# A change to a kernel

A Trainium2 kernel in Tile for eight cores. Each change is traced through the code before it is run; then its result is given, and at the end why.

## The inputs

From the reference program:

~~~python
D_MODEL = 2048
BATCH = 1
SEQ = 256
DEPTH = 1
DEC_BATCH = 1
DEC_SEQ = 512
PAST_LEN = 128
H_A = 8
DK_A = 128
DV_A = 128
W_A = H_A * DV_A
CONV_DIM = 2 * H_A * DK_A + H_A * DV_A
KCONV = 5
CHUNK = 64
H_B = 8
Q_LORA = 1536
KV_LORA = 512
D_NOPE = 128
D_ROPE = 64
DV_B = 128
W_B = H_B * DV_B
Q_BLOCK = 128
ROPE_THETA = 10000.0
EPS = 1e-6
IN_SPLITS = (CONV_DIM, W_A, H_A, H_A, H_A, H_A, Q_LORA, KV_LORA, D_ROPE, W_B, D_MODEL, D_MODEL)
N_IN = sum(IN_SPLITS)
kernel_name = 'hybrid_gdn_mla_gated_encoder'
_drawn_inputs = setup_float32
def setup_float32(seed: int = 0) -> dict:
    key = jax.random.key(0)
    ks = jax.random.split(key, 24)
    nrm = lambda k, shape, fan: jax.random.normal(k, shape, jnp.float32) * (fan ** -0.5)
    gain = lambda k, shape: 1.0 + 0.02 * jax.random.normal(k, shape, jnp.float32)
    def dt_bias(k):
        dt = jnp.exp(jax.random.uniform(k, (DEPTH, H_A), jnp.float32) * (math.log(0.1) - math.log(0.001)) + math.log(0.001))
        return dt + jnp.log(-jnp.expm1(-dt))
    def a_log(k):
        return jnp.log(jax.random.uniform(k, (DEPTH, H_A), jnp.float32, 1.0, 16.0))
    return {
        'x_prompt': jax.random.normal(ks[0], (BATCH, SEQ, D_MODEL), jnp.float32),
        'x_sample': jax.random.normal(ks[1], (DEC_BATCH, DEC_SEQ, D_MODEL), jnp.float32),
        'norm_in': gain(ks[2], (DEPTH, D_MODEL)),
        'w_in': nrm(ks[3], (DEPTH, D_MODEL, N_IN), D_MODEL),
        'conv_w': nrm(ks[4], (DEPTH, KCONV, CONV_DIM), KCONV),
        'a_log_f': a_log(ks[5]),
        'dt_bias_f': dt_bias(ks[6]),
        'a_log_b': a_log(ks[7]),
        'dt_bias_b': dt_bias(ks[8]),
        'o_norm_a': gain(ks[9], (DEPTH, DV_A)),
        'q_a_norm': gain(ks[10], (DEPTH, Q_LORA)),
        'w_q_b': nrm(ks[11], (DEPTH, Q_LORA, H_B * (D_NOPE + D_ROPE)), Q_LORA),
        'kv_a_norm': gain(ks[12], (DEPTH, KV_LORA)),
        'w_kv_b': nrm(ks[13], (DEPTH, KV_LORA, H_B * (D_NOPE + DV_B)), KV_LORA),
        'w_pa': nrm(ks[14], (DEPTH, W_A, D_MODEL), W_A),
        'w_pb': nrm(ks[15], (DEPTH, W_B, D_MODEL), W_B),
        'w_out': nrm(ks[16], (DEPTH, D_MODEL, D_MODEL), D_MODEL),
        'norm_f': gain(ks[17], (D_MODEL,)),
    }
def setup_float32(seed=0):
    import zlib
    import numpy as np
    out = dict(_drawn_inputs(seed))
    spreads = {}
    factors = {'norm_in': 5.514, 'o_norm_a': 28.193, 'q_a_norm': 8.0, 'kv_a_norm': 8.0, 'norm_f': 7.974}
    for name, (base, spread) in spreads.items():
        noise = np.random.default_rng([zlib.crc32(name.encode()), seed]).standard_normal(out[name].shape)
        drawn = base * np.exp(spread * noise) if base else spread * noise
        out[name] = __import__('jax').numpy.asarray(drawn.astype(out[name].dtype))
    for name, factor in factors.items():
        out[name] = (out[name] * factor).astype(out[name].dtype)
    return out
def setup_inputs():
    return {k: jnp.asarray(v).astype(jnp.bfloat16) for k, v in setup_float32(0).items()}
~~~

## The kernel

This version passes the check below. Parts that the changes do not touch are left out, as marked.

~~~python
from contextlib import ExitStack
import ml_dtypes
import numpy as np
from concourse import bass, mybir
from concourse.libnrt import PhysicalAddress, get_dma_mask_from_physical, logical_to_physical_core_id
BF = mybir.dt.bfloat16
F32 = mybir.dt.float32
AF = mybir.ActivationFunctionType
ALU = mybir.AluOpType
AX = mybir.AxisListType.X
ET = mybir.EngineType
GROUP = [list(range(8))]
EPS = 1e-6
NT = 6
ALL = ("core_a", "core_b", "hbm")
SEGS = ((0, 256), (256, 512))
def input_shard_spec():
    return {
        "w_q_b": (None, None, ALL),
        "w_kv_b": (None, None, ALL),
        "w_pa": (None, None, ALL),
        "w_pb": (None, None, ALL),
# ... lines 23 to 35 left out
        same = (j // (2 * b)) == (c // (2 * b))
# ... lines 37 to 45 left out
def kernel(tc, ins, outs):
    nc = tc.nc
    with ExitStack() as es:
        pid = nc.partition_id()
        R = es.enter_context(tc.sbuf_pool(name="R", bufs=1))
        C = es.enter_context(tc.sbuf_pool(name="c", bufs=1))
        W = es.enter_context(tc.sbuf_pool(name="wk", bufs=1))
        RO = es.enter_context(tc.sbuf_pool(name="rot", bufs=2))
        PS = es.enter_context(tc.psum_pool(name="ps", bufs=3))
        es.enter_context(tc.manual_schedule(engines={ET.PE, ET.Activation, ET.DVE, ET.SP}))
        _body(tc, nc, ins, outs, pid, R, C, W, RO, PS)
def _body(tc, nc, ins, outs, pid, R, C, W, RO, PS):
# ... lines 58 to 65 left out
    V, S, G, T, SY = nc.vector, nc.scalar, nc.gpsimd, nc.tensor, nc.sync
    K = 1024
    def psum(tag, shape, dt=F32, bufs=3):
        return PS.tile(shape, dt, tag=tag, name=tag, bufs=bufs)
    zer = C.tile([128, 512], BF, name="zer")
    G.memset(zer[:], 0.0)
    xs = R.tile([96, 2048], BF, offset=68 * K, name="xs")
    SY.dma_start(out=xs[0:32, :], in_=ins["x_prompt"][0, bass.ds(pid * 32, 32), :])
    SY.dma_start(out=xs[32:96, :], in_=ins["x_sample"][0, bass.ds(pid * 64, 64), :])
    cbt = C.tile([128, 128 + 1792 + 512], BF, name="cbt")
    SY.dma_start(out=cbt[:, 0:128], in_=cb_d[:, 0:128])
    ginb = C.tile([128, 16], BF, name="ginb")
    SY.dma_start(out=ginb[:], in_=ins["norm_in"].rearrange("o (k p) -> p (o k)", p=128))
    ident = cbt[:, 0:128]
    lv = cbt[:, 128:1920].rearrange("p (l d c) -> p l d c", l=7, d=2)
    trib = cbt[:, 1920:2176].rearrange("p (d c) -> p d c", d=2)
    mneg = cbt[:, 2176:2432].rearrange("p (d c) -> p d c", d=2)
    gin = C.tile([128, 16], F32, name="gin")
    def load_w(slot, off, cols=128):
        wt = R.tile([128, 16, cols], BF, offset=(24 + 4 * slot) * K, name=f"w{off}")
        SY.dma_start(out=wt[:], in_=w_in[:, bass.ds(pid * cols + off, cols)].rearrange("(k p) c -> p k c", p=128))
        return wt
    O_A, O_Q, O_R, O_GA, O_GB, O_MA, O_MB = 4096, 4128, 6176, 3072, 6240, 7264, 9312
    wk = load_w(0, 1024)
    ones = C.tile([128, 128], BF, name="ones")
    G.memset(ones[:], 1.0)
    onesf = C.tile([128, 128], F32, name="onesf")
# ... lines 93 to 95 left out
    for s in range(3):
        rw = [R.tile([128, n + 4], BF, offset=108 * K + s * 1600 + sg * 544, name=f"raw{s}{sg}") for sg, (_, n) in enumerate(SEGS)]
        for sg, (_, n) in enumerate(SEGS):
            G.memset(rw[sg][:, 0:2], 0.0)
            G.memset(rw[sg][:, n + 2:n + 4], 0.0)
        raws.append(rw)
    xg = [R.tile([128, 8, 4, 96], BF, offset=6 * K * j, name=f"xg{j}") for j in range(4)]
    ss = C.tile([96, 2], F32, name="ss")
    rs = C.tile([96, 1], F32, name="rs")
    def xn(sg, k):
        return xg[k // 4][:, :, k % 4, 0:32] if sg == 0 else xg[k // 4][:, :, k % 4, 32:96]
    mhalf = C.tile([128, 16], F32, name="mhalf")
    G.memset(mhalf[:], -0.5)
    def rsqrt(out, in_, bias):
        if bias:
            G.tensor_scalar(out=out, in0=in_, scalar1=bias, scalar2=1.0, op0=ALU.add, op1=ALU.mult)
            in_ = out
        n = int(np.prod(out.shape[1:]))
        mh = mhalf[0:out.shape[0], 0:n]
        if len(out.shape) == 3:
            mh = mh.rearrange("p (a b) -> p a b", a=out.shape[1])
        G.tensor_tensor(out=out, in0=in_, in1=mh, op=ALU.pow)
    R2048 = float(np.sqrt(2048.0))
    warm = C.tile([128, 1], F32, name="warm")
    S.activation(out=warm[:], in_=zer[:, 0:1], func=AF.Exp)
    junk = [R.tile([96, 1024], BF, offset=(60 + 2 * j) * K, name=f"junk{j}") for j in range(2)]
    S.activation(out=junk[0][:], in_=xs[:, 0:1024], func=AF.Square, scale=1.0 / R2048, accum_out=ss[:, 0:1])
    V.tensor_tensor_reduce(out=junk[1][:], in0=xs[:, 1024:2048], in1=xs[:, 1024:2048], scale=1.0 / 2048, scalar=0.0,
                           op0=ALU.mult, op1=ALU.add, accum_out=ss[:, 1:2])
    V.scalar_tensor_tensor(out=rs[:], in0=ss[:, 0:1], scalar=EPS, in1=ss[:, 1:2], op0=ALU.add, op1=ALU.add)
    rsqrt(rs[:], rs[:], 0.0)
    V.tensor_copy(out=gin[:], in_=ginb[:])
    xsend = [R.tile([128, 4, 96], BF, offset=64 * K + 768 * j, name=f"xsend{j}") for j in range(4)]
    with tc.collective(replica_groups=GROUP, shared_outs=[x[:] for x in xg], sems=4) as cc:
        def xscale(j):
            V.tensor_scalar(out=xs[:, j * 512:(j + 1) * 512], in0=xs[:, j * 512:(j + 1) * 512], scalar1=rs[:], scalar2=None, op0=ALU.mult)
        pts = {}
        def xtr(j):
            pts[j] = psum("gd", [128, 4, 96], BF)
            for kk in range(4):
                T.transpose(pts[j][:, kk, :], xs[:, (4 * j + kk) * 128:(4 * j + kk + 1) * 128], ident[0:96, 0:96])
# ... lines 137 to 139 left out
        for j in range(4):
# ... lines 141 to 143 left out
            for kk in range(2):
                k = 4 * j + kk
                S.activation(out=xsend[j][:, kk, :], in_=pt[:, kk, :], func=AF.Copy, scale=gin[:, k:k + 1])
            V.tensor_tensor(out=xsend[j][:, 2:4, :], in0=pt[:, 2:4, :],
                            in1=gin[:, 4 * j + 2:4 * j + 4].unsqueeze(2).broadcast_to((128, 2, 96)), op=ALU.mult)
            if j < 2:
                xscale(j + 2)
            if j == 3:
                gate = R.tile([128, 2], BF, offset=28 * K, name="gate")
                V.tensor_copy(out=gate[:], in_=xsend[3][:, 2, 0:2])
            inc = cc.remote_dma_broadcast_einops(xg[j][:].rearrange("p r k t -> p r (k t)"), xsend[j][:].rearrange("p k t -> p (k t)"),
                                                 remote_sem=cc.sems[j], repeat="R p f -> S p R f")
            cc.wait_inc(cc.sems[j], inc, acquire=[xg[j][:]])
    wq_a = R.tile([128, 16, 128], BF, offset=28 * K, name="wq_a")
    for h in range(2):
        SY.dma_start(out=wq_a[:, 8 * h:8 * h + 8, :],
                     in_=w_in[h * 1024:h * 1024 + 1024, bass.ds(pid * 128, 128)].rearrange("(k p) c -> p k c", p=128))
    cw = C.tile([128, 3, 5], BF, name="cw")
    cwf = C.tile([128, 3, 5], F32, name="cwf")
    for s in (1, 0, 2):
        SY.dma_start(out=cw[:, s, :], in_=ins["conv_w"][0][:, bass.ds(pid * 128 + s * 1024, 128)].rearrange("k c -> c k"))
    wabr = C.tile([128, 16, 96], BF, name="wabr")
    SY.dma_start(out=wabr[:, :, 0:64], in_=w_in[:, O_R:O_R + 64].rearrange("(k p) c -> p k c", p=128))
    SY.dma_start(out=wabr[:, :, 64:96], in_=w_in[:, O_A:O_A + 32].rearrange("(k p) c -> p k c", p=128))
    wv = load_w(2, 2048)
    wlat = load_w(3, O_Q, 256)
    SY.dma_start(out=cbt[:, 128:], in_=cb_d[:, 128:])
    cft = C.tile([128, 640], F32, name="cft")
    SY.dma_start(out=cft[:], in_=cf_d[:, :])
    tri = cft[:, 0:256].rearrange("p (d c) -> p d c", d=2)
    cs = cft[:, 256:640].rearrange("p (a t c) -> p a t c", a=2, t=NT)
    hp = C.tile([128, 4], F32, name="hp")
    hpb = C.tile([128, 4], BF, name="hpb")
    for n, k in enumerate(("a_log_f", "a_log_b", "dt_bias_f", "dt_bias_b")):
        SY.dma_start(out=hpb[:, n:n + 1], in_=ins[k].broadcast_to((128, 1)))
    onab = C.tile([128, 1], BF, name="onab")
    SY.dma_start(out=onab[:], in_=ins["o_norm_a"].rearrange("o p -> p o"))
    lgain = C.tile([128, 16], BF, name="lgain")
    SY.dma_start(out=lgain[:, 0:12], in_=ins["q_a_norm"].rearrange("o (k p) -> p (o k)", p=128))
    SY.dma_start(out=lgain[:, 12:16], in_=ins["kv_a_norm"].rearrange("o (k p) -> p (o k)", p=128))
    lg2 = C.tile([128, 2], F32, name="lg2")
    def project(wt, evac, c0=0, segs=(0, 1)):
        for sg in segs:
            n = SEGS[sg][1]
            pp = psum("acc", [128, n])
            for k in range(16):
                T.matmul(pp[:], lhsT=wt[:, k, c0:c0 + 128], rhs=xn(sg, k), start=(k == 0), stop=(k == 15))
                if k % 4 == 3:
                    if k == 15:
                        evac(pp, sg)
                    yield 4 * n / 1950.0
    def run(gen):
        for _ in gen:
            pass
    chan = [W.tile([128, 768], BF, name=f"ch{s}") for s in range(3)]
    caccs = {}
    def ev_conv(s):
        def ev(pp, sg):
            t0, n = SEGS[sg]
            raw = raws[s][sg]
            S.activation(out=raw[:, 2:n + 2], in_=pp[:], func=AF.Copy)
            if sg == 0:
                caccs[s] = R.tile([128, 768], F32, offset=(105 if s == 0 else 102) * K, name=f"cacc{s}")
            acc = caccs[s]
            V.tensor_scalar(out=acc[:, t0:t0 + n], in0=raw[:, 0:n], scalar1=cwf[:, s, 0:1], scalar2=None, op0=ALU.mult)
            for k in range(1, 5):
                V.scalar_tensor_tensor(out=acc[:, t0:t0 + n], in0=raw[:, k:k + n], scalar=cwf[:, s, k:k + 1],
                                       in1=acc[:, t0:t0 + n], op0=ALU.mult, op1=ALU.add)
        return ev
    def silu(s):
        acc = caccs[s]
        th = RO.tile([128, 768], BF, name="th", bufs=1)
        S.activation(out=th[:], in_=acc[:], func=AF.Tanh, scale=0.5)
        V.scalar_tensor_tensor(out=chan[s][:], in0=th[:], scalar=1.0, in1=acc[:], op0=ALU.add, op1=ALU.mult)
    ktok = W.tile([128, NT, 128], BF, name="ktok")
    qtok = W.tile([128, NT, 128], BF, name="qtok")
    vtok = W.tile([128, NT, 128], BF, name="vtok")
    kT = W.tile([128, 768], BF, name="kT")
    qT = W.tile([128, 768], BF, name="qT")
    def l2_a(s):
        sq = RO.tile([128, 768], BF, name="sq")
        V.tensor_tensor(out=sq[:], in0=chan[s][:], in1=chan[s][:], op=ALU.mult)
        return sq
    def l2_b(s, sq):
        pp = psum("gd", [128, NT])
        for t in range(NT):
            T.matmul(pp[:, t:t + 1], lhsT=sq[:, t * 128:(t + 1) * 128], rhs=ones[:, 0:1], start=True, stop=True)
        nss = W.tile([128, NT], F32, name=f"nss{s}")
        nrs = W.tile([128, NT], F32, name=f"nrs{s}")
        m = 128.0 if s == 0 else 1.0
        V.tensor_scalar(out=nss[:], in0=pp[:], scalar1=m, scalar2=4 * EPS * m, op0=ALU.mult, op1=ALU.add)
        rsqrt(nrs[:], nss[:], 0.0)
        pt = psum("gd", [128, NT, 128], BF)
        for t in range(NT):
            T.transpose(pt[:, t, :], chan[s][:, t * 128:(t + 1) * 128], ident)
        return pt, nrs
    def l2_c(s, pt, nrs):
        V.tensor_tensor(out=(qtok, ktok)[s][:], in0=pt[:], in1=nrs[:].unsqueeze(2).broadcast_to((128, NT, 128)), op=ALU.mult)
    def l2_d(s):
        src, dst = (qtok, ktok)[s], (qT, kT)[s]
        pt = psum("gd", [128, 768], BF)
        for t in range(NT):
            T.transpose(pt[:, t * 128:(t + 1) * 128], src[:, t, :], ident)
        S.activation(out=dst[:], in_=pt[:], func=AF.Copy)
    acc4 = {sg: psum("acc", [128, n]) for sg, (_, n) in enumerate(SEGS)}
    V.tensor_copy(out=cwf[:], in_=cw[:])
    for j in range(4):
# ... lines 251 to 255 left out
    LW = 2 * 768 + 24
    lat_t = {}
    sg_t = [W.tile([128, 768], BF, name=f"sg{i}") for i in range(2)]
    gm = [W.tile([128, 768], BF, name=f"gm{m}") for m in range(4)]
    tail = {}
    def allgather(dst, src, pat="R p f -> S p R f"):
        with tc.collective(replica_groups=GROUP, shared_outs=[dst], sems=1) as cc:
            (recv,) = cc.sems
            inc = cc.remote_dma_broadcast_einops(dst, src, remote_sem=recv, repeat=pat)
            cc.wait_inc(recv, inc, acquire=[dst])
    def f_lat():
        lsendf = R.tile([128, LW // 2], F32, offset=96 * K, name="lsend")
        lsend = lsendf[:].bitcast(BF)
        sqs = [RO.tile([128, 768], BF, name="sq") for m in range(2)]
        for m in range(2):
            def ev(pp, sg, m=m):
                t0, n = SEGS[sg]
                V.tensor_scalar(out=lsend[:, m * 768 + t0:m * 768 + t0 + n], in0=pp[:], scalar1=lg2[:, m:m + 1], scalar2=None, op0=ALU.mult)
                S.activation(out=sqs[m][:, t0:t0 + n], in_=pp[:], func=AF.Square)
            yield from project(wlat, ev, c0=m * 128)
        yield 0.5
        st = psum("acc", [128, NT, 2])
# ... lines 278 to 280 left out
        V.tensor_copy(out=lsendf[:, 768:LW // 2], in_=st[:].rearrange("p t m -> p (t m)"))
        latgf = R.tile([128, 8, LW // 2], F32, offset=56 * K, name="latg")
# ... lines 283 to 286 left out
    def f_gates():
        wgm.append(load_w(2, O_MB, 256))
        for i, wt in enumerate((wga, wgb)):
            def ev(pp, sg, i=i):
                t0, n = SEGS[sg]
                th = RO.tile([128, 512], BF, name="thg")
                S.activation(out=th[:, 0:n], in_=pp[:], func=AF.Tanh, scale=0.5)
                V.scalar_tensor_tensor(out=sg_t[i][:, t0:t0 + n], in0=th[:, 0:n], scalar=1.0, in1=pp[:], op0=ALU.add, op1=ALU.mult)
            yield from project(wt, ev)
            if i == 0:
                V.tensor_scalar(out=sg_t[0][:], in0=sg_t[0][:], scalar1=ona[:], scalar2=None, op0=ALU.mult)
    def f_gm():
        wgm.append(load_w(0, O_MA, 256))
        for m in range(4):
            def ev(pp, sg, m=m):
                t0, n = SEGS[sg]
                S.activation(out=gm[m][:, t0:t0 + n], in_=pp[:], func=AF.Tanh, scale=0.5)
                V.tensor_scalar(out=gm[m][:, t0:t0 + n], in0=gm[m][:, t0:t0 + n], scalar1=0.5, scalar2=0.5, op0=ALU.mult, op1=ALU.add)
            yield from project(wgm[m // 2], ev, c0=(m % 2) * 128)
    att = {}
    def att_head():
# ... lines 308 to 310 left out
        lss = W.tile([128, 2, NT], F32, name="lss")
        l2 = W.tile([128, 2, 12], F32, name="l2")
        V.tensor_reduce(out=l2[:, 0, :], in_=lst[:, 0:6, :].rearrange("p r f -> p f r"), axis=AX, op=ALU.add)
        V.tensor_reduce(out=l2[:, 1, :], in_=lst[:, 6:8, :].rearrange("p r f -> p f r"), axis=AX, op=ALU.add)
        V.tensor_reduce(out=lss[:].rearrange("p a t -> p (a t)"), in_=l2[:].rearrange("p a (t m) -> p (a t) m", m=2), axis=AX, op=ALU.add)
        lrs = W.tile([128, 2, NT], F32, name="lrs")
        V.tensor_scalar(out=lss[:, 0, :], in0=lss[:, 0, :], scalar1=1.0 / 1536, scalar2=None, op0=ALU.mult)
        V.tensor_scalar(out=lss[:, 1, :], in0=lss[:, 1, :], scalar1=1.0 / 512, scalar2=None, op0=ALU.mult)
        rsqrt(lrs[:], lss[:], EPS)
        att["lrs"], att["latg"] = lrs, latg
    def f_proj():
        lrs, latg = att["lrs"], att["latg"]
        def lat(j, t):
            return latg[:, j // 2, (j % 2) * 768 + t * 128:(j % 2) * 768 + (t + 1) * 128]
        qt = R.tile([128, NT, 256], BF, offset=87 * K, name="qt")
        kt = R.tile([128, NT, 256], BF, offset=90 * K, name="kt")
        vt = R.tile([128, NT, 128], BF, offset=93 * K, name="vt")
        G.memset(qt[:, :, 192:256], 0.0)
        G.memset(kt[:, :, 192:256], 0.0)
        qpe = R.tile([128, NT, 64], F32, offset=96768, name="qpe")
        for t in range(NT):
            pk = psum("acc", [128, 256])
            for j in range(4):
                T.matmul(pk[:], lhsT=lat(12 + j, t), rhs=wkv[:, j, :], start=(j == 0), stop=(j == 3))
            S.activation(out=kt[:, t, 0:128], in_=pk[:, 0:128], func=AF.Copy, scale=lrs[:, 1, t:t + 1])
            V.tensor_scalar(out=vt[:, t, :], in0=pk[:, 128:256], scalar1=lrs[:, 1, t:t + 1], scalar2=None, op0=ALU.mult)
            yield 0.55
            pq = psum("acc", [128, 192])
            for j in range(12):
                T.matmul(pq[:], lhsT=lat(j, t), rhs=wq[:, j, :], start=(j == 0), stop=(j == 11))
                if j == 5:
                    yield 0.6
            S.activation(out=qt[:, t, 0:128], in_=pq[:, 0:128], func=AF.Copy, scale=lrs[:, 0, t:t + 1])
            V.tensor_scalar(out=qpe[:, t, :], in0=pq[:, 128:192], scalar1=lrs[:, 0, t:t + 1], scalar2=None, op0=ALU.mult)
            yield 0.6
        wp = {}
        for nm in ("w_pb", "w_pa"):
            wp[nm] = R.tile([128, 8, 256], BF, offset=(56 + 4 * len(wp)) * K, name=nm)
            SY.dma_start(out=wp[nm][:], in_=ins[nm][0].rearrange("(k p) c -> p k c", p=128))
        wo = R.tile([128, 16, 256], BF, offset=64 * K, name="wo")
        SY.dma_start(out=wo[:], in_=ins["w_out"][0].rearrange("(k p) c -> p k c", p=128))
        gf = W.tile([128, 256], BF, name="gf")
        SY.dma_start(out=gf[:], in_=ins["norm_f"].rearrange("(o c) -> o c", o=1).broadcast_to((128, 256)))
        tail.update(wp=wp, wo=wo, gf=gf)
        yield 0.01
        for src, dst in ((abr[:, :, 0:64], kt), (qpe, qt)):
            t1, t2 = src[:, :, 0:32], src[:, :, 32:64]
            a = RO.tile([128, NT, 32], F32, name="ra", bufs=1)
            b = RO.tile([128, NT, 32], F32, name="rb", bufs=1)
            G.tensor_tensor(out=a[:], in0=t1, in1=cs[:, 0], op=ALU.mult)
            G.tensor_tensor(out=b[:], in0=t2, in1=cs[:, 1], op=ALU.mult)
            G.tensor_tensor(out=dst[:, :, 128:160], in0=a[:], in1=b[:], op=ALU.subtract)
            a2 = RO.tile([128, NT, 32], F32, name="ra2", bufs=1)
            b2 = RO.tile([128, NT, 32], F32, name="rb2", bufs=1)
            e2 = G if dst is kt else V
            e2.tensor_tensor(out=a2[:], in0=t1, in1=cs[:, 1], op=ALU.mult)
            e2.tensor_tensor(out=b2[:], in0=t2, in1=cs[:, 0], op=ALU.mult)
            e2.tensor_tensor(out=dst[:, :, 160:192], in0=a2[:], in1=b2[:], op=ALU.add)
        tr = {}
        for n, (nm, src, c0) in enumerate((("k", kt, 0), ("kp", kt, 128), ("q", qt, 0), ("qp", qt, 128))):
            pt = psum("acc", [128, 768], BF)
            for t in range(NT):
                T.transpose(pt[:, t * 128:(t + 1) * 128], src[:, t, c0:c0 + 128], ident)
            dst = R.tile([128, 768], BF, offset=96 * K + 1536 * n, name=f"T{nm}")
            if n % 2 == 0:
                V.tensor_copy(out=dst[:], in_=pt[:])
            else:
                S.activation(out=dst[:], in_=pt[:], func=AF.Copy)
            tr[nm] = dst
            yield 0.45
        att.update(tr=tr, vt=vt)
    def f_soft():
        tr, vt = att["tr"], att["vt"]
        ob = W.tile([128, 768], BF, name="ob")
        sc = float(192 ** -0.5)
        st = {}
        def scores(t):
            k0, nk = (0, 2) if t < 2 else (2, 4)
            ksl = slice(k0 * 128, (k0 + nk) * 128)
            qsl = slice(t * 128, (t + 1) * 128)
# ... lines 391 to 393 left out
            mx = RO.tile([128, 1], F32, name="mx")
            V.reduce_max(out=mx[:], in_=pp[:], axis=AX)
            V.tensor_scalar(out=mx[:], in0=mx[:], scalar1=-sc, scalar2=None, op0=ALU.mult)
            pb = RO.tile([128, 512], BF, name="pb")
            sm = RO.tile([128, 1], F32, name="sm")
            S.activation(out=pb[:, 0:nk * 128], in_=pp[:], func=AF.Exp, scale=sc, bias=mx[:], accum_out=sm[:])
            V.reciprocal(out=sm[:], in_=sm[:])
            V.tensor_scalar(out=pb[:, 0:nk * 128], in0=pb[:, 0:nk * 128], scalar1=sm[:], scalar2=None, op0=ALU.mult)
            st[t] = (k0, nk, pb)
        def ptrans(t):
            k0, nk, pb = st[t]
            pt = psum("acc", [128, nk * 128], BF)
            for k in range(nk):
                T.transpose(pt[:, k * 128:(k + 1) * 128], pb[:, k * 128:(k + 1) * 128], ident)
            pT = RO.tile([128, 512], BF, name="pT")
            S.activation(out=pT[:, 0:nk * 128], in_=pt[:], func=AF.Copy)
            st[t] = (k0, nk, pT)
        def pv(t):
            k0, nk, pT = st[t]
            qsl = slice(t * 128, (t + 1) * 128)
            po = psum("acc", [128, 128])
            for k in range(nk):
                T.matmul(po[:], lhsT=vt[:, k0 + k, :], rhs=pT[:, k * 128:(k + 1) * 128], start=(k == 0), stop=(k == nk - 1))
            V.scalar_tensor_tensor(out=ob[:, qsl], in0=po[:], scalar=0.5, in1=sg_t[1][:, qsl], op0=ALU.mult, op1=ALU.mult)
# ... lines 418 to 427 left out
        obg = R.tile([128, 8, 768], BF, offset=80 * K + 512, name="obg")
        allgather(obg[:], ob[:])
        tail["obg"] = obg
    def f_mix(a, m, ratio):
        debt = 0.0
        for c in a:
            yield c
            debt += c * ratio
            while debt > 0:
                c = next(m, None)
                if c is None:
                    break
                debt -= c
                yield c
    def chain():
        yield from f_lat()
        yield from f_gates()
        att_head()
        g = f_gm()
        for _ in range(3):
            yield next(g)
        yield from f_mix(f_proj(), g, 0.15)
        yield from f_mix(f_soft(), g, 1.5)
        yield from g
    filler = chain()
    fstate = [0.0]
    def fill(us):
        fstate[0] += us
        while fstate[0] > 0:
            c = next(filler, None)
            if c is None:
                fstate[0] = 0.0
                return
            fstate[0] -= c
    wga = load_w(0, O_GA)
    def stepped(gen, at):
        for i, _ in enumerate(gen):
            if i in at:
                at[i]()
    sq, nt = {}, {}
    def silu_sq(s):
        silu(s)
        sq[s] = l2_a(s)
    asend = R.tile([96, 100], F32, offset=72 * K, name="asend")
    G.memset(asend[:, 64:68], 0.0)
    def abr_own():
        pp = psum("acc", [96, 96])
        for k in range(16):
            T.matmul(pp[:], lhsT=xsend[k // 4][:, k % 4, :], rhs=wabr[:, k, :], start=(k == 0), stop=(k == 15))
        S.activation(out=asend[:, 0:64], in_=pp[:, 0:64], func=AF.Copy)
        S.activation(out=asend[:, 68:100], in_=pp[:, 64:96], func=AF.Copy)
    stepped(project(wq_a, ev_conv(0)), {5: lambda: silu_sq(1), 6: abr_own})
    araw = R.tile([96, 8, 100], F32, offset=73 * K, name="araw")
    allgather(araw[:], asend[:])
    G.tensor_copy(out=araw[:, :, 64:68], in_=araw[:, :, 68:100].rearrange("p r (f h) -> p r f h", f=4)[:, :, :, bass.ds(pidg, 1)].rearrange("p r f o -> p r (f o)"))
    abr = W.tile([128, NT, 68], F32, name="abr")
    for a in range(4):
        SY.dma_start(out=abr[32 * a:32 * a + 32, 0:2, :], in_=araw[0:32, a:8:4, 0:68])
    for a in range(2):
        SY.dma_start(out=abr[64 * a:64 * a + 64, 2:6, :], in_=araw[32:96, a:8:2, 0:68])
    stepped(project(wv, ev_conv(2)), {6: lambda: nt.update(k=l2_b(1, sq[1])), 7: lambda: silu_sq(0)})
    V.tensor_copy(out=lg2[:], in_=lgain[:, bass.ds(pid * 2, 2)])
    fill(1.6)
    l2_c(1, *nt["k"])
    wgb = load_w(1, O_GB)
    wq = R.tile([128, 12, 192], BF, offset=80 * K + 512, name="wq")
    SY.dma_start(out=wq[:], in_=ins["w_q_b"][0].rearrange("(k p) c -> p k c", p=128))
    wkv = R.tile([128, 4, 256], BF, offset=85 * K, name="wkv")
    SY.dma_start(out=wkv[:], in_=ins["w_kv_b"][0].rearrange("(k p) c -> p k c", p=128))
    V.tensor_copy(out=hp[:], in_=hpb[:])
    ona = C.tile([128, 1], F32, name="ona")
    V.tensor_scalar(out=ona[:], in0=onab[:], scalar1=0.5, scalar2=None, op0=ALU.mult)
    fill(3.5)
    nt["q"] = l2_b(0, sq[0])
    l2_d(1)
    beta = W.tile([128, 2, NT], F32, name="beta")
    S.activation(out=beta[:], in_=abr[:, :, 66:68].rearrange("p t d -> p d t"), func=AF.Tanh, scale=0.5)
    V.tensor_scalar(out=beta[:], in0=beta[:], scalar1=0.5, scalar2=0.5, op0=ALU.mult, op1=ALU.add)
    xgt = W.tile([128, 2, NT], F32, name="xgt")
    sp = W.tile([128, 2, NT], F32, name="sp")
    for d in range(2):
        V.tensor_scalar(out=xgt[:, d, :], in0=abr[:, :, 64 + d], scalar1=hp[:, 2 + d:3 + d], scalar2=None, op0=ALU.add)
    nal = W.tile([128, 2], F32, name="nal")
    S.activation(out=nal[:], in_=hp[:, 0:2], func=AF.Exp)
    S.activation(out=sp[:], in_=xgt[:], func=AF.Abs)
    S.activation(out=sp[:], in_=sp[:], func=AF.Exp, scale=-1.0)
    S.activation(out=sp[:], in_=sp[:], func=AF.Ln, bias=1.0)
    fill(3.0)
    l2_c(0, *nt["q"])
    V.scalar_tensor_tensor(out=xgt[:], in0=xgt[:], scalar=0.0, in1=sp[:], op0=ALU.max, op1=ALU.add)
    g = W.tile([128, 2, NT], F32, name="g")
    for d in range(2):
        V.tensor_scalar(out=g[:, d, :], in0=xgt[:, d, :], scalar1=nal[:, d:d + 1], scalar2=-1.0, op0=ALU.mult, op1=ALU.mult)
    ghb = W.tile([128, 2, NT], BF, name="ghb")
    glb = W.tile([128, 2, NT], BF, name="glb")
    V.tensor_copy(out=ghb[:], in_=g[:])
    V.tensor_tensor(out=glb[:], in0=g[:], in1=ghb[:], op=ALU.subtract)
# ... lines 525 to 530 left out
    gc = W.tile([128, 24], F32, name="gc")
    V.tensor_copy(out=gc[:], in_=pc[:])
    egc = W.tile([128, 24], F32, name="egc")
    S.activation(out=egc[:], in_=gc[:], func=AF.Exp)
    kd = W.tile([128, 12], F32, name="kd")
    V.tensor_tensor(out=kd[:], in0=gc[:, 12:24], in1=gc[:, 0:12], op=ALU.subtract)
    S.activation(out=kd[:], in_=kd[:], func=AF.Exp)
# ... lines 538 to 541 left out
    for t in range(NT):
        T.transpose(pt[:, t * 128:(t + 1) * 128], chan[2][:, t * 128:(t + 1) * 128], ident)
    S.activation(out=vtok[:].rearrange("p t c -> p (t c)"), in_=pt[:], func=AF.Copy, scale=0.5)
    pgs = [psum("ot", [128, 2, 128], bufs=2), psum("ot", [128, 4, 128], bufs=2)]
    TP = ((0, 2), (2, 4))
# ... lines 547 to 551 left out
    for d in range(2):
        E[d] = R.tile([128, 6, 128], BF, offset=44 * K + 1536 * d, name=f"E{d}")
        AT[d] = R.tile([128, 6, 128], BF, offset=47 * K + 1536 * d, name=f"AT{d}")
        aT[d] = R.tile([128, 6, 128], BF, offset=50 * K + 1536 * d, name=f"aT{d}")
        ke[d] = R.tile([128, 6, 128], BF, offset=53 * K + 1536 * d, name=f"ke{d}")
        qe[d] = R.tile([128, 6, 128], BF, offset=123 * K + 1536 * d, name=f"qe{d}")
        kdec[d] = R.tile([128, 6, 128], BF, offset=126 * K + 1536 * d, name=f"kdec{d}")
        dif = RO.tile([128, 6, 128], F32, name="dif", bufs=1)
        er = RO.tile([128, 6, 128], BF, name="er", bufs=1)
        for h in range(2):
            pr = psum("gd", [128, 3, 128])
            for u in range(3):
                for n, gg in enumerate((ghb, glb)):
                    T.matmul(pr[:, u, :], lhsT=gg[:, d, h * 3 + u:h * 3 + u + 1].broadcast_to((128, 128)), rhs=trib[:, d, :], start=(n == 0), stop=(n == 1))
            for u in range(3):
                t = h * 3 + u
                V.scalar_tensor_tensor(out=dif[:, t, :], in0=pr[:, u, :], scalar=gc[:, d * 6 + t:d * 6 + t + 1], in1=mneg[:, d, :],
                                       op0=ALU.subtract, op1=ALU.add)
            S.activation(out=er[:, h * 3:h * 3 + 3, :], in_=pr[:], func=AF.Exp)
            fill(1.0)
        S.activation(out=E[d][:], in_=dif[:], func=AF.Exp)
        (V, G)[d].tensor_tensor(out=AT[d][:], in0=E[d][:], in1=beta[:, d, :].unsqueeze(2).broadcast_to((128, 6, 128)), op=ALU.mult)
        G.tensor_tensor(out=qe[d][:].rearrange("p t c -> p (t c)"), in0=er[:].rearrange("p t c -> p (t c)"), in1=qT[:], op=ALU.mult)
    def masked(l, d, eng):
        bt = RO.tile([128, 6, 128], BF, name=f"bt{d}")
        eng.tensor_tensor(out=bt[:], in0=AT[d][:], in1=lv[:, l, d, :].unsqueeze(1).broadcast_to((128, 6, 128)), op=ALU.mult)
        return bt
    def half(ap, b, par):
        return ap.rearrange("p t (n two b) -> p t n two b", two=2, b=b)[:, :, :, par, :]
    U, Tm = {}, {}
    for d in range(2):
# ... lines 583 to 585 left out
        U[d] = R.tile([128, 6, 128], BF, offset=114 * K + 1536 * d, name=f"U{d}")
        V.tensor_tensor(out=U[d][:], in0=ident.unsqueeze(1).broadcast_to((128, 6, 128)), in1=bt[:], op=ALU.subtract)
# ... lines 588 to 591 left out
        Tm[d] = R.tile([128, 6, 128], BF, offset=117 * K + 1536 * d, name=f"Tm{d}")
        S.activation(out=Tm[d][:], in_=pt[:], func=AF.Copy)
    bts = {(1, d): masked(1, d, (V, G)[d]) for d in range(2)}
    for t0, n in TP:
# ... lines 596 to 602 left out
    for l in range(1, 7):
        b = 2 ** l
        X = {}
        for d in range(2):
            ev, od = (0, 1) if d == 0 else (1, 0)
            X[d] = RO.tile([128, 6, 128], BF, name=f"X{d}")
            G.memset(half(X[d][:], b, od), 0.0)
            px = psum("gd", [128, 6, 64])
            for u in range(6):
                T.matmul(px[:, u, :], lhsT=bts[l, d][:, u, :], rhs=half(Tm[d][:], b, ev)[:, u], start=True, stop=True)
            S.activation(out=half(X[d][:], b, ev), in_=px[:].rearrange("p t (n b) -> p t n b", b=b), func=AF.Copy)
            if l < 6:
                bts[l + 1, d] = masked(l + 1, d, (V, G)[d])
        if l < 5:
            dst, col = ((ke, egc), (kdec, kd))[(l - 1) // 2]
            d = (l - 1) % 2
            for t in range(NT):
                S.activation(out=dst[d][:, t, :], in_=ktok[:, t, :], func=AF.Copy, scale=col[:, d * 6 + t:d * 6 + t + 1])
        fill(1.2)
        if l < 6:
            for d in range(2):
                ev, od = (0, 1) if d == 0 else (1, 0)
                pw = psum("gd", [128, 6, 64])
                for u in range(6):
                    T.matmul(pw[:, u, :], lhsT=U[d][:, u, :], rhs=half(X[d][:], b, ev)[:, u], start=True, stop=True)
                V.tensor_tensor(out=half(Tm[d][:], b, ev), in0=half(Tm[d][:], b, ev), in1=pw[:].rearrange("p t (n b) -> p t n b", b=b), op=ALU.subtract)
        for d in range(2):
            ev, od = (0, 1) if d == 0 else (1, 0)
            pu = psum("ot", [128, 6, 64], bufs=2)
            for u in range(6):
# ... lines 633 to 637 left out
    for d in range(2):
        nwT[d] = R.tile([128, 6, 128], BF, offset=120 * K + 1536 * d, name=f"nwT{d}")
        for h in range(2):
            pw = psum("gd", [128, 3, 128])
            for u in range(3):
                T.matmul(pw[:, u, :], lhsT=ke[d][:, h * 3 + u, :], rhs=U[d][:, h * 3 + u, :], start=True, stop=True)
            S.activation(out=nwT[d][:, h * 3:h * 3 + 3, :], in_=pw[:], func=AF.Copy, scale=-1.0)
        fill(0.5)
    oa = W.tile([128, 768], BF, name="oa")
    oP = [psum("ot", [128, 2, 128], bufs=2), psum("ot", [128, 4, 128], bufs=2)]
    for sg, (_, n) in enumerate(SEGS):
        T.matmul(oP[sg][:].rearrange("p t c -> p (t c)"), lhsT=zer[:, 0:128], rhs=zer[:, 0:n], start=True, stop=False)
    chains = [(0, 0, [0, 1]), (0, 1, [1, 0]), (1, 0, [2, 3, 4, 5]), (1, 1, [5, 4, 3, 2])]
    state = {}
    oss = W.tile([128, NT], F32, name="oss")
    ors = W.tile([128, NT], F32, name="ors")
    R128 = float(np.sqrt(128.0))
    def o_norm1(sg):
        t0, n = SEGS[sg]
        for t in range(t0 // 128, (t0 + n) // 128):
            junk = RO.tile([128, 128], BF, name="junko")
            S.activation(out=junk[:], in_=oP[sg][:, t - t0 // 128, :], func=AF.Square, scale=1.0 / R128, accum_out=oss[:, t:t + 1])
        c = slice(t0 // 128, (t0 + n) // 128)
        rsqrt(ors[:, c], oss[:, c], EPS)
    def o_norm1b(sg):
        t0, n = SEGS[sg]
        c = slice(t0 // 128, (t0 + n) // 128)
        on = R.tile([128, n], BF, offset=102 * K + 1536 * sg, name=f"on{sg}")
        V.tensor_tensor(out=on[:].rearrange("p (t c) -> p t c", c=128), in0=oP[sg][:],
                        in1=ors[:, c].unsqueeze(2).broadcast_to((128, n // 128, 128)), op=ALU.mult)
        return on
    def o_norm2(sg, on):
        t0, n = SEGS[sg]
        pp = psum("gd", [128, n], BF)
        for u in range(n // 128):
            T.transpose(pp[:, u * 128:(u + 1) * 128], on[:, u * 128:(u + 1) * 128], ident)
        V.tensor_tensor(out=oa[:, t0:t0 + n], in0=pp[:], in1=sg_t[0][:, t0:t0 + n], op=ALU.mult)
    for step in range(4):
        act = [(ci,) + c for ci, c in enumerate(chains) if step < len(c[2])]
        vns = {}
        for ci, sg, d, tiles in act:
            t = tiles[step]
            Sb = state.get(ci)
            pv = psum("gd", [128, 128])
            T.matmul(pv[:], lhsT=U[d][:, t, :], rhs=vtok[:, t, :], start=True, stop=Sb is None)
            if Sb is not None:
                T.matmul(pv[:], lhsT=nwT[d][:, t, :], rhs=Sb[:], start=False, stop=True)
            vn = RO.tile([128, 128], BF, name=f"vn{ci}")
            S.activation(out=vn[:], in_=pv[:], func=AF.Copy, scale=beta[:, d, t:t + 1])
            vns[ci] = vn
        fill(0.9)
        for ci, sg, d, tiles in act:
            t = tiles[step]
            td = d * 6 + t
            Sb = state.get(ci)
            if step + 1 < len(tiles):
                pS = psum("gd", [128, 128])
                T.matmul(pS[:], lhsT=kdec[d][:, t, :], rhs=vns[ci][:], start=True, stop=True)
                Sn = RO.tile([128, 128], BF, name=f"S{ci}")
                if Sb is None:
                    V.tensor_copy(out=Sn[:], in_=pS[:])
                else:
                    V.scalar_tensor_tensor(out=Sn[:], in0=Sb[:], scalar=egc[:, 12 + td:13 + td], in1=pS[:], op0=ALU.mult, op1=ALU.add)
                state[ci] = Sn
            oo = oP[sg][:, t - 2 * sg, :]
            last = step + 1 == len(tiles)
            T.matmul(oo, lhsT=aT[d][:, t, :], rhs=vns[ci][:], start=False, stop=False)
            if Sb is not None:
                T.matmul(oo, lhsT=qe[d][:, t, :], rhs=Sb[:], start=False, stop=last and d == 1)
        fill(0.9)
        if step == 1:
            o_norm1(0)
        if step == 2:
            o_norm2(0, o_norm1b(0))
    o_norm1(1)
    fill(2.8)
    ons = o_norm1b(1)
    fill(1.5)
    o_norm2(1, ons)
    oag = R.tile([128, 8, 768], BF, offset=44 * K, name="oag")
    allgather(oag[:], oa[:])
    fill(1000.0)
    obg, wp, wo, gf = tail["obg"], tail["wp"], tail["wo"], tail["gf"]
    def final(i):
        fss = W.tile([128, 2], F32, name=f"fss{i}")
        V.tensor_reduce(out=fss[:], in_=fins[i][:, :, :, 128].rearrange("p r t -> p t r"), axis=AX, op=ALU.add)
        V.tensor_tensor(out=fss[:], in0=fss[:], in1=pays[i][:, :, 128], op=ALU.add)
        V.tensor_scalar(out=fss[:], in0=fss[:], scalar1=1.0 / 2048, scalar2=None, op0=ALU.mult)
        rsqrt(fss[:], fss[:], EPS)
        finb = fins[i][:].rearrange("p r t c -> p (r t c)").bitcast(BF).rearrange("p (r t c) -> p r t c", r=7, t=2)
        payb = pays[i][:].rearrange("p t c -> p (t c)").bitcast(BF).rearrange("p (t c) -> p t c", t=2)
        for u in range(2):
            t = 2 * i + u
            yo = R.tile([128, 8, 256], BF, offset=(44 + 4 * (t % 3)) * K, name=f"yo{t}")
            if u == 0:
                V.tensor_scalar(out=yo[:, 0, :], in0=payb[:, u, 0:256], scalar1=fss[:, u:u + 1], scalar2=None, op0=ALU.mult)
                V.tensor_scalar(out=yo[:, 1:8, :], in0=finb[:, :, u, 0:256], scalar1=fss[:, u:u + 1], scalar2=None, op0=ALU.mult)
            else:
                S.activation(out=yo[:, 0, :], in_=payb[:, u, 0:256], func=AF.Copy, scale=fss[:, u:u + 1])
                S.activation(out=yo[:, 1:8, :], in_=finb[:, :, u, 0:256], func=AF.Copy, scale=fss[:, u:u + 1])
            dst = outs[0][0, t * 128:(t + 1) * 128, :] if t < 2 else outs[1][0, (t - 2) * 128:(t - 1) * 128, :]
            SY.dma_start(out=dst, in_=yo[:].rearrange("p r c -> p (r c)"))
    mb = R.tile([128, 2, 768], BF, offset=29 * K, name="mb")
    for m in range(2):
        for (t0, n) in SEGS:
            pp = psum("acc", [128, n])
            for k in range(8):
                T.matmul(pp[:], lhsT=wp["w_pb"][:, k, m * 128:(m + 1) * 128], rhs=obg[:, k, t0:t0 + n], start=(k == 0), stop=(k == 7))
            V.tensor_tensor(out=mb[:, m, t0:t0 + n], in0=pp[:], in1=gm[m][:, t0:t0 + n], op=ALU.mult)
    xr = R.tile([128, NT, 256], BF, offset=32 * K, name="xr")
    SY.dma_start(out=xr[:, 0:2, :], in_=ins["x_prompt"][0, :, bass.ds(pid * 256, 256)].rearrange("(t p) c -> p t c", p=128))
    SY.dma_start(out=xr[:, 2:6, :], in_=ins["x_sample"][0, :, bass.ds(pid * 256, 256)].rearrange("(t p) c -> p t c", p=128))
    mgs, fins, pays = [], [], {}
    for i in range(3):
        mgs.append(R.tile([128, 8, 512], BF, offset=(103 + 8 * i) * K, name=f"mg{i}"))
        fins.append(R.tile([128, 7, 2, 129], F32, offset=i * 7232, name=f"fin{i}"))
        G.memset(fins[i][:], 0.0)
    with tc.collective(replica_groups=GROUP, shared_outs=[x[:] for x in mgs + fins], sems=6) as cc:
        for i in range(3):
            sl = slice(i * 256, (i + 1) * 256)
            ms = R.tile([128, 2, 256], BF, offset=26 * K + 1024 * i, name=f"ms{i}")
            for m in range(2):
                pp = psum("acc", [128, 256])
                for k in range(8):
                    T.matmul(pp[:], lhsT=wp["w_pa"][:, k, m * 128:(m + 1) * 128], rhs=oag[:, k, sl], start=(k == 0), stop=(k == 7))
                tm = R.tile([128, 256], F32, offset=(95 + m) * K, name=f"tm{i}{m}")
                V.tensor_tensor(out=tm[:], in0=pp[:], in1=gm[2 + m][:, sl], op=ALU.mult)
                V.tensor_tensor(out=ms[:, m, :], in0=tm[:], in1=mb[:, m, sl], op=ALU.add)
            inc = cc.remote_dma_broadcast_einops(mgs[i][:], ms[:].rearrange("p m t -> p (m t)"), remote_sem=cc.sems[i], repeat="R p f -> S p R f")
            cc.wait_inc(cc.sems[i], inc, acquire=[mgs[i][:]])
        for i in range(3):
            pay = pays[i] = R.tile([128, 2, 129], F32, offset=97 * K + 1056 * i, name=f"pay{i}")
            payb = pay[:].rearrange("p t c -> p (t c)").bitcast(BF).rearrange("p (t c) -> p t c", t=2)
            for u in range(2):
                t = 2 * i + u
                pp = psum("acc", [128, 256])
                for j in range(16):
                    c0 = (j % 2) * 256 + u * 128
                    T.matmul(pp[:], lhsT=mgs[i][:, j // 2, c0:c0 + 128], rhs=wo[:, j, :], start=(j == 0), stop=(j == 15))
                y = R.tile([128, 256], F32, offset=(93 + t % 2) * K, name=f"y{t}")
                V.tensor_tensor(out=y[:], in0=pp[:], in1=xr[:, t, :], op=ALU.add)
                V.tensor_tensor(out=payb[:, u, 0:256], in0=y[:], in1=gf[:], op=ALU.mult)
                junk2 = R.tile([128, 256], BF, offset=101 * K, name=f"junk2{t}")
                S.activation(out=junk2[:], in_=y[:], func=AF.Square, accum_out=pay[:, u, 128:129])
            for arm in tc.SwitchCoreId([ET.Pool], n=128):
                rank = arm.logical % 8
                base = arm.logical - rank
                dst = PhysicalAddress.from_phys(logical_to_physical_core_id(base, arm.node_id_4))
                if rank == 0:
                    phys = [logical_to_physical_core_id(base + r, arm.node_id_4) for r in range(1, 8)]
                    n = sum(get_dma_mask_from_physical(p, dst.phys).bit_count() for p in phys)
                    cc.wait_inc(cc.sems[3 + i], n, acquire=[fins[i][:]])
                else:
                    cc.remote_dma(fins[i][:, rank - 1], pay[:], remote_sem=cc.sems[3 + i], pid=dst.pnc, routing_id=dst.rid,
                                  dma_engine_mask=get_dma_mask_from_physical(arm.pa.phys, dst.phys))
            if i > 0:
                final(i - 1)
        final(2)
~~~

## The check

Each version is built for the chip and then run in the instruction-level simulator with its race detector on. The run must end, and the outputs must be finite and agree with the reference within bounds. A version can fail by a data race, a semaphore race, a deadlock, NaN or inf, wrong values, a read of memory that it has not written, or a refusal by the build. The simulator fills memory that was never written with NaN and refuses most reads of bytes that still belong to an earlier tile. Tile gives a tile its slot at its first write; tiles of one tag take their slots in the order in which the code first writes them, while other ready work may be reordered; a deadlock over slots is found when the kernel is built.

## Change 1, to the kernel above

~~~diff
--- before.py
+++ after.py
@@ -718,25 +718,20 @@
     allgather(oag[:], oa[:])
     fill(1000.0)
     obg, wp, wo, gf = tail["obg"], tail["wp"], tail["wo"], tail["gf"]
+    TG = ((0, 1), (2, 3), (4,), (5,))
     def final(i):
-        fss = W.tile([128, 2], F32, name=f"fss{i}")
+        nt = len(TG[i])
+        fss = W.tile([128, nt], F32, name=f"fss{i}")
         V.tensor_reduce(out=fss[:], in_=fins[i][:, :, :, 128].rearrange("p r t -> p t r"), axis=AX, op=ALU.add)
-        V.tensor_tensor(out=fss[:], in0=fss[:], in1=pays[i][:, :, 128], op=ALU.add)
-        V.tensor_scalar(out=fss[:], in0=fss[:], scalar1=1.0 / 2048, scalar2=None, op0=ALU.mult)
-        rsqrt(fss[:], fss[:], EPS)
-        finb = fins[i][:].rearrange("p r t c -> p (r t c)").bitcast(BF).rearrange("p (r t c) -> p r t c", r=7, t=2)
-        payb = pays[i][:].rearrange("p t c -> p (t c)").bitcast(BF).rearrange("p (t c) -> p t c", t=2)
-        for u in range(2):
-            t = 2 * i + u
+        rsqrt(fss[:], fss[:], 0.0)
+        finb = fins[i][:].rearrange("p r t c -> p (r t c)").bitcast(BF).rearrange("p (r t c) -> p r t c", r=9, t=nt)
+        for u, t in enumerate(TG[i]):
             yo = R.tile([128, 8, 256], BF, offset=(44 + 4 * (t % 3)) * K, name=f"yo{t}")
-            if u == 0:
-                V.tensor_scalar(out=yo[:, 0, :], in0=payb[:, u, 0:256], scalar1=fss[:, u:u + 1], scalar2=None, op0=ALU.mult)
-                V.tensor_scalar(out=yo[:, 1:8, :], in0=finb[:, :, u, 0:256], scalar1=fss[:, u:u + 1], scalar2=None, op0=ALU.mult)
-            else:
-                S.activation(out=yo[:, 0, :], in_=payb[:, u, 0:256], func=AF.Copy, scale=fss[:, u:u + 1])
-                S.activation(out=yo[:, 1:8, :], in_=finb[:, :, u, 0:256], func=AF.Copy, scale=fss[:, u:u + 1])
+            V.tensor_scalar(out=yo[:, 0:5, :], in0=finb[:, 0:5, u, 0:256], scalar1=fss[:, u:u + 1], scalar2=None, op0=ALU.mult)
+            S.activation(out=yo[:, 5:8, :], in_=finb[:, 5:8, u, 0:256], func=AF.Copy, scale=fss[:, u:u + 1])
             dst = outs[0][0, t * 128:(t + 1) * 128, :] if t < 2 else outs[1][0, (t - 2) * 128:(t - 1) * 128, :]
-            SY.dma_start(out=dst, in_=yo[:].rearrange("p r c -> p (r c)"))
+            with tc.If(pid == 0):
+                SY.dma_start(out=dst, in_=yo[:].rearrange("p r c -> p (r c)"))
     mb = R.tile([128, 2, 768], BF, offset=29 * K, name="mb")
     for m in range(2):
         for (t0, n) in SEGS:
@@ -747,12 +742,16 @@
     xr = R.tile([128, NT, 256], BF, offset=32 * K, name="xr")
     SY.dma_start(out=xr[:, 0:2, :], in_=ins["x_prompt"][0, :, bass.ds(pid * 256, 256)].rearrange("(t p) c -> p t c", p=128))
     SY.dma_start(out=xr[:, 2:6, :], in_=ins["x_sample"][0, :, bass.ds(pid * 256, 256)].rearrange("(t p) c -> p t c", p=128))
-    mgs, fins, pays = [], [], {}
+    mgs, fins = [], []
     for i in range(3):
         mgs.append(R.tile([128, 8, 512], BF, offset=(103 + 8 * i) * K, name=f"mg{i}"))
-        fins.append(R.tile([128, 7, 2, 129], F32, offset=i * 7232, name=f"fin{i}"))
-        G.memset(fins[i][:], 0.0)
-    with tc.collective(replica_groups=GROUP, shared_outs=[x[:] for x in mgs + fins], sems=6) as cc:
+    off = 0
+    for i, ts in enumerate(TG):
+        fins.append(R.tile([128, 9, len(ts), 129], F32, offset=off, name=f"fin{i}"))
+        off += -(-9 * len(ts) * 129 * 4 // 32) * 32
+        G.memset(fins[i][:, 1:8], 0.0)
+        G.memset(fins[i][:, 8], EPS)
+    with tc.collective(replica_groups=GROUP, shared_outs=[x[:] for x in mgs] + [x[:, 1:8] for x in fins], sems=7) as cc:
         for i in range(3):
             sl = slice(i * 256, (i + 1) * 256)
             ms = R.tile([128, 2, 256], BF, offset=26 * K + 1024 * i, name=f"ms{i}")
@@ -765,20 +764,19 @@
                 V.tensor_tensor(out=ms[:, m, :], in0=tm[:], in1=mb[:, m, sl], op=ALU.add)
             inc = cc.remote_dma_broadcast_einops(mgs[i][:], ms[:].rearrange("p m t -> p (m t)"), remote_sem=cc.sems[i], repeat="R p f -> S p R f")
             cc.wait_inc(cc.sems[i], inc, acquire=[mgs[i][:]])
-        for i in range(3):
-            pay = pays[i] = R.tile([128, 2, 129], F32, offset=97 * K + 1056 * i, name=f"pay{i}")
-            payb = pay[:].rearrange("p t c -> p (t c)").bitcast(BF).rearrange("p (t c) -> p t c", t=2)
-            for u in range(2):
-                t = 2 * i + u
+        for i, ts in enumerate(TG):
+            pay = fins[i][:, 0]
+            payb = pay.rearrange("p t c -> p (t c)").bitcast(BF).rearrange("p (t c) -> p t c", t=len(ts))
+            for u, t in enumerate(ts):
                 pp = psum("acc", [128, 256])
                 for j in range(16):
-                    c0 = (j % 2) * 256 + u * 128
-                    T.matmul(pp[:], lhsT=mgs[i][:, j // 2, c0:c0 + 128], rhs=wo[:, j, :], start=(j == 0), stop=(j == 15))
+                    c0 = (j % 2) * 256 + (t % 2) * 128
+                    T.matmul(pp[:], lhsT=mgs[t // 2][:, j // 2, c0:c0 + 128], rhs=wo[:, j, :], start=(j == 0), stop=(j == 15))
                 y = R.tile([128, 256], F32, offset=(93 + t % 2) * K, name=f"y{t}")
                 V.tensor_tensor(out=y[:], in0=pp[:], in1=xr[:, t, :], op=ALU.add)
                 V.tensor_tensor(out=payb[:, u, 0:256], in0=y[:], in1=gf[:], op=ALU.mult)
                 junk2 = R.tile([128, 256], BF, offset=101 * K, name=f"junk2{t}")
-                S.activation(out=junk2[:], in_=y[:], func=AF.Square, accum_out=pay[:, u, 128:129])
+                S.activation(out=junk2[:], in_=y[:], func=AF.Square, scale=1.0 / R2048, accum_out=pay[:, u, 128:129])
             for arm in tc.SwitchCoreId([ET.Pool], n=128):
                 rank = arm.logical % 8
                 base = arm.logical - rank
@@ -786,10 +784,10 @@
                 if rank == 0:
                     phys = [logical_to_physical_core_id(base + r, arm.node_id_4) for r in range(1, 8)]
                     n = sum(get_dma_mask_from_physical(p, dst.phys).bit_count() for p in phys)
-                    cc.wait_inc(cc.sems[3 + i], n, acquire=[fins[i][:]])
+                    cc.wait_inc(cc.sems[3 + i], n, acquire=[fins[i][:, 1:8]])
                 else:
-                    cc.remote_dma(fins[i][:, rank - 1], pay[:], remote_sem=cc.sems[3 + i], pid=dst.pnc, routing_id=dst.rid,
+                    cc.remote_dma(fins[i][:, rank], pay, remote_sem=cc.sems[3 + i], pid=dst.pnc, routing_id=dst.rid,
                                   dma_engine_mask=get_dma_mask_from_physical(arm.pa.phys, dst.phys))
             if i > 0:
                 final(i - 1)
-        final(2)
+        final(len(TG) - 1)
~~~

### Trace

1. Hunks in order.
 - `final`: adds `TG = ((0, 1), (2, 3), (4,), (5,))`. `fss` becomes `[128, nt]`. The separate add of `pays`, the 1/2048 scaling and the EPS bias go. `finb` has r=9, and both engines write slices of each `yo`.
 - The output DMA moves under `tc.If(pid == 0)`.
 - Allocation: `pays` goes. Four `fins` of `[128, 9, len(ts), 129]` F32 sit at a running `off` in pool `R`. Slots 1:8 are set to zero and slot 8 to EPS. `shared_outs` takes `x[:, 1:8]`, and `sems` goes from 6 to 7.
 - Payload loop: four groups, with `pay = fins[i][:, 0]`, `mgs[t // 2]`, column `(t % 2) * 128`, and the Square scaled by `1.0 / R2048`.
 - Remote send: `fins[i][:, rank]`, with `acquire` on `[:, 1:8]`.
 - The last call becomes `final(len(TG) - 1)`.

2. Is the arithmetic of `final` intact?
 - Square with scale 1/R2048 gives y²/2048 per element, so slot 0 and the peers' slots carry partial means.
 - The reduce runs over r = 0..8: own, seven peers, and EPS once from slot 8. `rsqrt(..., 0.0)` then skips the bias branch and applies `pow` at -0.5.
 - This is the same value as before, and `fss` is written before it is read. The values agree.

3. Shapes of `finb`.
 - For i=0, the free size is 9·2·129 = 2322 F32, or 4644 BF, which splits as 9·2·258.
 - For i=2 it is 9·1·258 = 2322 BF.
 - Columns 0:256 are the payload. F32 column 128 is BF 256:258, so the accumulator does not meet the payload.
 - `yo[:, 0:5]` and `yo[:, 5:8]` cover eight ranks, and slot 8 is not copied out.
 - Local `nt` shadows the outer dict only inside `final`. The dict's last use, `l2_c(0, *nt["q"])`, is earlier and at the outer level.

4. Matmul indices.
 - Group 0: t=0,1 use `mgs[0]`, c0 offsets 0 and 128.
 - Group 1: t=2,3 use `mgs[1]`.
 - Group 2: t=4 uses `mgs[2]`, offset 0. Group 3: t=5 uses `mgs[2]`, offset 128.
 - Each `mgs` is acquired by `cc.wait_inc(cc.sems[i], ...)` for i in 0..2 before this loop. Indices are right.

5. Semaphores.
 - The three broadcasts use `sems[0..2]`. The groups use `sems[3 + i]` for i=0..3, that is 3..6, and `sems=7` provides them.
 - Each has one waiting arm (rank 0) and seven senders, with `n` counted from the masks as before. No semaphore is shared between groups.

6. Who writes slots 0 and 1:8?
 - Slot 0 is written by the multiply with `gf` (256 BF) and by `accum_out` for column 128, before the send and before `final`.
 - On ranks 1..7, slots 1:8 hold the zeros of the memset, so `fss` stays finite there, and those cores store nothing.
 - On rank 0, peers overwrite 1:8, and the `acquire` covers exactly that slice. Remote destinations `fins[i][:, rank]` for rank 1..7 lie within the shared slice.

7. The `If`: only core 0 holds the full sum, so only it stores. The body is one DMA on SP. `yo0` and `yo3` share 44K (t % 3 = 0), and so do 1,4 and 2,5. The later one waits for the earlier DMA, which needs nothing later. No cycle from this.

8. Placement of `fins`, in bytes. `off += -(-9 * len(ts) * 129 * 4 // 32) * 32` parses as a round-up to 32.
 - 9·2·129·4 = 9288, rounded to 9312. 9·1·129·4 = 4644, rounded to 4672.
 - `fin0`: 0 to 9288. `fin1`: 9312 to 18600. `fin2`: 18624 to 23268. `fin3`: 23296 to 27940.
 - Before, the last one ended at 2·7232 + 7224 = 21688.

9. Does 27940 meet a neighbour?
 - `ms` is placed by `offset=26 * K + 1024 * i`, each `[128, 2, 256]` BF = 1024 bytes.
 - `ms0`: 26624 to 27648. `ms1`: 27648 to 28672. `ms2`: 28672 to 29696.
 - `fin3` covers all of `ms0` and the first 292 bytes of `ms1`. In slots of 516 bytes, 26624 is 3328 into `fin3`, so the overlap starts within slot 6 and runs through slots 7 and 8.
 - The old `w` slot 0 weights (24576 to 32768) lie below too, but their last reads end by `fill(1000.0)`. They are dead by then.

10. Are the lifetimes of `fin3` and `ms0` disjoint?
 - First writes in code order: `G.memset(fins[i][:, 1:8], 0.0)` for i=3 comes before the collective. `ms0` is first written by `V.tensor_tensor(out=ms[:, m, :], ...)` inside it, at i=0.
 - `fin3`'s last readers are the two copies to `yo5` in `final(3)`, the last call of the kernel. It is therefore live throughout `ms0`'s use.

11. The dependencies, with `fin3` placed first.
 - `ms0`'s first write needs bytes that belong to `fin3`, so it waits for `fin3`'s release.
 - That release follows `final(3)`, which reads `fins[3]` after slot 0 is written from `pp` for t=5.
 - That `pp` reads `mgs[2]`, filled by the third broadcast from every core's `ms2`.
 - On the vector engine, in manual order, `ms2` is written after `ms0`, and the writes for t=5 come later still. Hence `ms0` waits for work that stands behind it on its own queue: a cycle.

12. Could Pool's memsets be late, since `manual_schedule` does not list Pool, and so let `ms0` go first?
 - Then `fin3` waits for the release of `ms0` and `ms1`, which follows their broadcasts.
 - `fins[3][:, 1:8]` is a `shared_outs` entry of the same collective, and its memset stands in the code ahead of it. How the builder ties the two is not printed.
 - If the collective's opening waits for that memset, this order closes on itself too. If it does not, this order would escape, but it requires the memset to be passed over although its space, freed by the same dead weights as `ms0`'s, is ready. The written order puts it first.

13. Would overlap without a wait be harmless? No. `ms0` would overwrite the EPS and zero slots of `fin3`, and `final(3)` would reduce over column 128 of slot 8 (27936 to 27940), inside `ms1`. That would be a refused read or a wrong value, so no reading leaves it sound.

14. Remaining places.
 - Start 23296 is a multiple of 32 and of 4. `mb` at 29696 lies past 27940, and `xr` at 32768 as well.
 - The old 97K range of `pay` is simply unused. `y` at 93K and 94K and `junk2` at 101K are as before.
 - GpSimd touches only SBUF here; the Trainium skill states that it has no PSUM access, and the memsets and `pow` respect that.

15. Weighing. Arithmetic, indices, semaphore counts and slot-0 writes close. The fault is the layout: `fin3` ends 1316 bytes past 26K and holds the space of `ms0` and `ms1` until the end of the kernel, while the work that ends its life depends on `ms0`. The forecast is a deadlock over space, found when the kernel is built. A refused read of another tile's bytes is the lesser possibility.

Verdict before the run: it deadlocks (chance of passing: 4 in 100).

### Result

The version deadlocked.

~~~text
concourse.bass_interp.DeadlockException: Deadlock detected!
Tile ms0_1946 (needed by I-1958, InstTensorTensor from kernel.py::764) is waiting for a slot of tag 'offset=26624 bytes=1024 bufs=1 align_bytes=32' of pool 'R' (bufs=1); live tiles on the bytes of that tag's free slots: fin3_1941.
Tile acc_2001 (needed by I-2002, InstMatmult from kernel.py::761) is waiting for a slot of tag 'acc' (without tag= or offset=, a tile's tag is its name) of pool 'ps' (bufs=3); all of that tag's slots are held by acc_1959, acc_1974, acc_1986.
If the tiles on a line above must be live at the same time, raise bufs= for their tag or give some of them another tag.
If tiles on the same bytes must be live at the same time, give one of them other bytes, for example with offset= or a larger ring window.
Core 0, ins I-1969, InstTensorTensor from kernel.py::763 deadlocked waiting for instruction I-1958, InstTensorTensor from kernel.py::764 to start in instruction I-1969
Core 0, ins I-1970, InstTensorTensor from kernel.py::764 deadlocked waiting for instruction I-1969, InstTensorTensor from kernel.py::763 to complete in instruction I-1970
Core 0, ins I-1971, InstRemoteDMABroadcastHostgenTriggerAnt from kernel.py::765 deadlocked waiting for instruction I-1970, InstTensorTensor from kernel.py::764 to complete in instruction I-1971
Core 0, ins I-1971, InstRemoteDMABroadcastHostgenTriggerAnt from kernel.py::765 deadlocked waiting for instruction I-1958, InstTensorTensor from kernel.py::764 to complete in instruction I-1971
Core 0, ins I-1972, InstRemoteWaitInc from kernel.py::766 deadlocked waiting for instruction I-1971, InstRemoteDMABroadcastHostgenTriggerAnt from kernel.py::765 to complete in instruction I-1972
Core 0, ins I-1984, InstTensorTensor from kernel.py::763 deadlocked waiting for instruction I-1970, InstTensorTensor from kernel.py::764 to start in instruction I-1984
[cut]
~~~

## Trying a fix

Steps 9 to 11 found it: the message's live `fin3_1941` holds the 1024 bytes at offset 26624 that `ms0_1946`, at line 764, waits for. The `acc_2001` line follows from that. The `ms` tiles need other bytes; removing `pay` freed 97K to 100K.

~~~diff
--- before.py
+++ after.py
@@ -755,5 +755,5 @@
         for i in range(3):
             sl = slice(i * 256, (i + 1) * 256)
-            ms = R.tile([128, 2, 256], BF, offset=26 * K + 1024 * i, name=f"ms{i}")
+            ms = R.tile([128, 2, 256], BF, offset=97 * K + 1024 * i, name=f"ms{i}")
             for m in range(2):
                 pp = psum("acc", [128, 256])
~~~

The `ms` tiles now fill 97K to 100K, between `tm` ending at 97K and `junk2` at 101K. The `Tk`, `Tkp` and `Tq` tiles there were last read in `f_soft`, drained before the final projection. `fin3` ends at 27940, below `mb` at 29696. The remaining risk is a fault hidden behind the deadlock, chiefly `tc.If(pid == 0)` around the output DMA or the partial `shared_outs` slices. No count changes. Chance of passing: 80 in 100.

The patched version passed the check.

The run confirms that the patched version builds and passes with all of the change kept, so the suspected `tc.If(pid == 0)` and the partial `shared_outs` slices hold in the simulator; it was not run on a chip. The patch cures the fault and gives up no part of the change. That `Tk`, `Tkp` and `Tq` are last read in `f_soft` rests partly on left-out lines; the run reports no conflict there.

## Why change 1 failed

A tile's bytes are free for the next one only after its last use, and the first write in code order takes them. A tile read in the kernel's last call therefore must not lie on bytes that another tile has yet to write in work on which that call depends. Before the change, the three `fins` ended at 2·7232 + 7224 = 21688, below 26·1024 = 26624, so the `ms` tiles never met them, although the `fins` were held just as long.

On a chip. The build stops while the instructions are being ordered, so no program exists and nothing reaches a chip.

The trace in hindsight. Steps 9 to 11 hold and decided it: the byte ranges, the order of the first writes and the way round through `ms2` to t=5. The doubt in step 12, whether Pool's memsets could come late and let `ms0` in first, is settled by the message, which shows the tile of `fins` live and `ms0` waiting. Step 12 is inexact where it says that the space of `fin3` is freed by the same dead weights as that of `ms0`: `fin3` begins at 23296 and so also lies on the last 1280 bytes of `xg3`, which ends at 24576. Those bytes, too, are last read in the projections that `fill(1000.0)` drains, so the forecast does not change. The other branches in steps 12 and 13 were not run.

To carry over. When tiles at a running `off` grow, compare the new end with every hand-placed `offset=` in the same pool, and for each overlap ask whether the earlier tile's last read depends on the later tile's first write. If it does, the two wait for each other, as the message shows here, and by the check such a deadlock over slots is found when the kernel is built.
